# A change to a kernel

A Trainium2 kernel in raw Bass. Each change is traced through the code before it is run; then its result is given, and at the end why.

## The inputs

From the reference program:

~~~python
D_MODEL = 1024
BATCH = 1
SEQ = 2048
DEPTH = 1
GRID_W = 64
CTX_LEN = 256
MIX_W = D_MODEL
HEAD_DIM = 64
GDN_W = MIX_W // 2
HGRN_W = MIX_W - GDN_W
GDN_HEADS = GDN_W // HEAD_DIM
HGRN_HEADS = HGRN_W // HEAD_DIM
CONV_W = 3
CHUNK = 64
D_FF = 4 * D_MODEL
N_MOD = 6
EPS = 1e-6
LB_FLOOR = 1e-30
IN_SIZES = (3 * GDN_W, GDN_W, 4 * GDN_HEADS, HGRN_W, HGRN_W, HGRN_W, HGRN_W, HGRN_W)
N_IN = 4 * GDN_W + 4 * GDN_HEADS + 5 * HGRN_W
kernel_name = 'hybrid_gdn_hgrn2_prefix_dit'
_drawn_inputs = setup_inputs
def setup_inputs(seed: int = 0) -> dict:
    key = jax.random.key(seed)
    ks = jax.random.split(key, 20)
    nrm = lambda k, shape, s: jax.random.normal(k, shape, jnp.float32) * s
    x = nrm(ks[0], (BATCH, SEQ, D_MODEL), 1.0)
    c = nrm(ks[1], (BATCH, D_MODEL), 1.0)
    ctx = nrm(ks[2], (BATCH, CTX_LEN, D_MODEL), 1.0)
    c_ctx = nrm(ks[3], (D_MODEL,), 1.0)
    w_mod = nrm(ks[4], (DEPTH, D_MODEL, N_MOD * D_MODEL), D_MODEL ** -0.5)
    b_mod = nrm(ks[5], (DEPTH, N_MOD * D_MODEL), 0.02)
    norm1_g = 1.0 + nrm(ks[6], (DEPTH, D_MODEL), 0.05)
    norm2_g = 1.0 + nrm(ks[7], (DEPTH, D_MODEL), 0.05)
    w_in = nrm(ks[8], (DEPTH, D_MODEL, N_IN), D_MODEL ** -0.5)
    conv_w = nrm(ks[9], (DEPTH, CONV_W, 3 * GDN_W), CONV_W ** -0.5)
    a_log = jnp.log(jax.random.uniform(ks[10], (DEPTH, 2, GDN_HEADS), jnp.float32, 1.0, 16.0))
    dt_bias = jnp.log(jnp.expm1(jax.random.uniform(ks[11], (DEPTH, 2, GDN_HEADS), jnp.float32, 1e-3, 1e-1)))
    gdn_norm_g = 1.0 + nrm(ks[12], (DEPTH, HEAD_DIM), 0.05)
    hgrn_norm_g = 1.0 + nrm(ks[13], (DEPTH, HEAD_DIM), 0.05)
    lb_logits = nrm(ks[14], (DEPTH, 2, HGRN_W), 0.5)
    w_out = nrm(ks[15], (DEPTH, MIX_W, D_MODEL), MIX_W ** -0.5)
    w_mlp1 = nrm(ks[16], (DEPTH, D_MODEL, D_FF), D_MODEL ** -0.5)
    w_mlp2 = nrm(ks[17], (DEPTH, D_FF, D_MODEL), D_FF ** -0.5)
    final_g = 1.0 + nrm(ks[18], (D_MODEL,), 0.05)
    return {'x': x, 'c': c, 'ctx': ctx, 'c_ctx': c_ctx, 'w_mod': w_mod, 'b_mod': b_mod,
            'norm1_g': norm1_g, 'norm2_g': norm2_g, 'w_in': w_in, 'conv_w': conv_w,
            'a_log': a_log, 'dt_bias': dt_bias, 'gdn_norm_g': gdn_norm_g, 'hgrn_norm_g': hgrn_norm_g,
            'lb_logits': lb_logits, 'w_out': w_out, 'w_mlp1': w_mlp1, 'w_mlp2': w_mlp2, 'final_g': final_g}
def setup_inputs(seed=0):
    import zlib
    import numpy as np
    out = dict(_drawn_inputs(seed))
    spreads = {}
    factors = {'ctx': 6.992, 'c_ctx': 5.646, 'gdn_norm_g': 3.738, 'hgrn_norm_g': 4.815}
    for name, (base, spread) in spreads.items():
        noise = np.random.default_rng([zlib.crc32(name.encode()), seed]).standard_normal(out[name].shape)
        drawn = base * np.exp(spread * noise) if base else spread * noise
        out[name] = __import__('jax').numpy.asarray(drawn.astype(out[name].dtype))
    for name, factor in factors.items():
        out[name] = (out[name] * factor).astype(out[name].dtype)
    return out
~~~

## The kernel

This version passes the check below. Parts that the changes do not touch are left out, as marked.

~~~python
from contextlib import ExitStack
import numpy as np
import concourse.bass as bass
from concourse import mybir
from concourse.alu_op_type import AluOpType as ALU
F32 = mybir.dt.float32
F32R = mybir.dt.float32r
I32 = mybir.dt.int32
ACT = mybir.ActivationFunctionType
AX_X = mybir.AxisListType.X
ds = bass.ds
P = 128
D = 1024
KT = D // P
SEQ, CTX = 2048, 256
TOK = CTX + SEQ
HD = 64
HEADS = 8
PAIRS = HEADS // 2
GRID_W = 64
ROWS = SEQ // GRID_W
CH = 64
NCH = TOK // CH
CCH = CTX // CH
# ... lines 25 to 29 left out
TB = 512
# ... lines 31 to 33 left out
V_BMOD, V_G1, V_G2, V_GF, V_CONV, V_LB, V_GDN, V_HGRN, V_END = 0, 48, 56, 64, 72, 108, 116, 117, 118
# ... lines 35 to 38 left out
def constants():
# ... lines 40 to 46 left out
    u, w, back = r % CH, c % CH, c // CH == 1
# ... lines 48 to 50 left out
    for k, s in enumerate((2, 4, 8, 16, 32)):
        blk = u // (2 * s) == w // (2 * s)
# ... lines 53 to 64 left out
def prime(eng, *sems):
    for s in sems:
        eng.sem_inc(s, 1)
def phase_mod(nc, e):
    with ExitStack() as ctx:
        def sb(n, s, dt=F32):
            return ctx.enter_context(nc.sbuf_tensor(n, s, dt))
        def sem(n):
            return ctx.enter_context(nc.semaphore(n))
# ... lines 74 to 195 left out
def phase_norm(nc, e):
    with ExitStack() as ctx:
        def sb(n, s, dt=F32):
            return ctx.enter_context(nc.sbuf_tensor(n, s, dt))
        def sem(n):
            return ctx.enter_context(nc.semaphore(n))
# ... lines 202 to 204 left out
        rt = sb("n_rt", [P, TB])
# ... lines 206 to 209 left out
        sq_ready, sq_used, sum_ready = sem("n_sq_ready"), sem("n_sq_used"), sem("n_sum")
        root_ready, inv_ready, ht_ready, hi_ready, full_ready, lo_ready = (
# ... lines 212 to 217 left out
        with nc.Block() as block:
            @block.sync
            def _(sp):
                def one(b, i, n, g0, s0):
                    if i is not None:
                        sp.wait_ge(x_turned, b * KT)
                    src = e.ctx[0] if i is None else e.x[0][ds(i * TB, TB), :]
# ... lines 225 to 246 left out
            def _(act):
                prime(act, xt_out)
                def one(b, i, n, g0, s0):
# ... lines 250 to 255 left out
                    if i is not None:
                        act.wait_ge(xt_ready, (b + 1) * KT)
                        act.dma_start(e.xT[:, :, ds(i * TB, TB)].rearrange("k p t -> p k t"), xt[:, :, :]).then_inc(xt_out, 16)
# ... lines 259 to 261 left out
                    nc.scalar.activation(rt[:, 0:n], pq[:, 0:n], ACT.Sqrt, bias=e.eps[:, :], scale=1.0 / D).then_inc(root_ready, 1)
                    for k in range(KT):
                        act.wait_ge(ht_ready, b * KT + (k + 1))
                        off = 0 if i is None else i * TB + CTX
                        nc.scalar.activation(e.h_hi[:, k, ds(off, n)], ht[:, k % 2, 0:n], ACT.Identity,
                                             bias=e.mod[:, s0 + k:s0 + k + 1],
                                             scale=e.gain[:, g0 + k:g0 + k + 1]).then_inc(hi_ready, 1)
                blocks(act, one)
            @block.vector
            def _(dve):
                def one(b, i, n, g0, s0):
                    for k in range(KT):
# ... lines 274 to 276 left out
                        dve.tensor_tensor(sq[:, k % 2, 0:n], xt[:, k, 0:n], xt[:, k, 0:n], ALU.mult).then_inc(sq_ready, 1)
                    dve.wait_ge(root_ready, b + 1)
                    dve.reciprocal(rt[:, 0:n], rt[:, 0:n]).then_inc(inv_ready, 1)
                    dve.wait_ge(inv_ready, b + 1)
                    off = 0 if i is None else i * TB + CTX
                    def parts(k):
                        dve.wait_ge(hi_ready, b * KT + (k + 1))
                        dve.tensor_scalar(ht[:, k % 2, 0:n], ht[:, k % 2, 0:n], e.gain[:, g0 + k:g0 + k + 1],
                                          e.mod[:, s0 + k:s0 + k + 1], ALU.mult, ALU.add).then_inc(full_ready, 1)
                        dve.wait_ge(full_ready, b * KT + (k + 1))
                        dve.tensor_tensor(e.h_lo[:, k, ds(off, n)], ht[:, k % 2, 0:n],
                                          e.h_hi[:, k, ds(off, n)].bitcast(F32), ALU.subtract).then_inc(lo_ready, 1)
                    for k in range(KT):
                        if i is not None or k >= 2:
                            dve.wait_ge(lo_ready, b * KT + (k - 1))
                        dve.tensor_tensor(ht[:, k % 2, 0:n], xt[:, k, 0:n], rt[:, 0:n], ALU.mult).then_inc(ht_ready, 1)
                        if k:
                            parts(k - 1)
                    parts(KT - 1)
                blocks(dve, one)
KINDS = [("q", 0, True), ("k", 512, True), ("v", 1024, True), ("ga", 1536, False),
         ("hq", 2080, False), ("hff", 2592, True), ("hfb", 3104, True), ("hv", 3616, True), ("gb", 4128, False)]
AB_COL, AB_W = 2048, 4 * HEADS
TILES = 4
PW = TOK + 4
def phase_project(nc, e):
    with ExitStack() as ctx:
        def sb(n, s, dt=F32):
            return ctx.enter_context(nc.sbuf_tensor(n, s, dt))
        def sem(n):
            return ctx.enter_context(nc.semaphore(n))
# ... lines 308 to 315 stand in the diff
        pg = ctx.enter_context(nc.psum_tensor("p_pg", [P, 5, 512], F32))
        pn = ctx.enter_context(nc.psum_tensor("p_pn", [P, 3, 512], F32))
# ... lines 318 to 349 stand in the diff
                    b.mul += 2 * TILES
                b.acty += n * TILES
# ... lines 352 to 375 stand in the diff
        with nc.Block() as block:
            @block.sync
            def _(sp):
                sp.dma_start(raw[:, 0, :, 0:AB_W], win[:, :, AB_COL:AB_COL + AB_W]).then_inc(w_in[0], 16)
                sp.dma_start(raw[:, 1], win[:, :, 0:P]).then_inc(w_in[1], 16)
# ... lines 381 to 387 stand in the diff
                    if j == 0:
                        for d in range(2):
                            r = src[row + 8 * d:row + 8 * d + 8, 0:TOK]
# ... lines 391 to 408 stand in the diff
                            step = {"ga": 2 * P + AB_W, "gb": 0}.get(kind, 2 * P)
                            nxt = i * step + (col + (u + 2) * P) if step else col + (u + 2) * P
                            src = win[:, :, ds(nxt, P)]
# ... lines 412 to 428 stand in the diff
                        for j, (w, h) in enumerate(((whi, e.h_hi), (whi, e.h_lo), (wlo, e.h_hi))):
                            last = nc.tensor.matmul(pg[0:m, bank, 0:n], w[:, q, k, 0:m], h[:, k, hoff:hoff + n],
                                                    start=(k == 0 and j == 0), stop=(k == KT - 1 and j == 2))
                    last.then_inc(group_full, 1)
# ... lines 433 to 467 stand in the diff
                        act.wait_ge(group_full, groups)
                    nc.scalar.activation(whi[:, q, :, 0:m], raw[:, q, :, 0:m], ACT.Copy).then_inc(w_hi, 1)
                split(0, 16, None, AB_W)
# ... lines 471 to 486 stand in the diff
                    with act.Fori(0, TILES // 2) as i:
                        for u in range(2):
                            t = b.tile + u
                            q = (t + 1) % 2
# ... lines 491 to 564 stand in the diff
                dve.wait_ge(ab_d, 1)
                dve.wait_ge(ab_a, 8)
                dve.tensor_tensor(g, g, m, ALU.add).then_inc(ab_d, 1)
                dve.wait_ge(ab_d, 2)
                dve.tensor_scalar(g, g, e.nexpa[:, :], None, ALU.mult).then_inc(ab_d, 1)
                dve.wait_ge(ab_d, 3)
                dve.memset(m, 1.0).then_inc(ab_d, 1)
# ... lines 572 to 658 stand in the diff
    return n0 * per + c if i is None else i * per + (n0 * per + c)
def phase_gdn(nc, e):
    with nc.cleanup_on_exit(), ExitStack() as ctx:
        def sb(n, s, dt=F32):
            return ctx.enter_context(nc.sbuf_tensor(n, s, dt))
        def sem(n):
            return nc.alloc_semaphore(name=n)
        W = [2, PAIRS, CH]
        msk = sb("g_msk", [P, K_PAIR + 1 - K_INCL, P])
        rows = sb("g_rows", [72, 8, P])
        colq = sb("g_colq", [P, 5, NCH, 2, PAIRS])
        glq = sb("g_glq", [P, NCH, 2, 2, 2])
        kqa, kqvb = sb("g_kqa", [P, 2, 2, PAIRS, CH]), sb("g_kqvb", [P, 2, 3, PAIRS, CH])
        grow = sb("g_grow", [P, *W])
        cola, colb, glb = sb("g_cola", [P, 3, 2, PAIRS]), sb("g_colb", [P, 2, 2, PAIRS]), sb("g_glb", [P, 2, PAIRS])
        dd, ee, ei, c1, c1e, c2 = (sb("g_" + n, [P, *W]) for n in ("dd", "ee", "ei", "c1", "c1e", "c2"))
        nn, nn2, tt, tt2, ttb, am, amb = (sb("g_" + n, [P, *W]) for n in ("nn", "nn2", "tt", "tt2", "ttb", "am", "amb"))
# ... lines 676 to 698 left out
        def blocks(k):
            return msk[:, k - K_INCL:k - K_INCL + 2, :].rearrange("p (o k) (w t) -> p o (k w) t", o=1, t=CH).to_broadcast([P, *W])
        def col(t):
            return t.unsqueeze(3).to_broadcast([P, *W])
        def steps(eng, first, body):
            first()
            body(None, 0, True, False, True)
            with eng.Fori(0, NCH - 2) as i:
                body(i, 1, True, True, True)
            body(None, NCH - 1, True, True, False)
# ... lines 709 to 713 left out
        with nc.Block() as block:
            @block.sync
            def _(sp):
# ... lines 717 to 723 left out
                def load_kqa(i, n):
                    for g in range(2):
                        src = e.skqv[:, ds(chunks(i, n)[g], 1), 0:2 * PAIRS]
                        sp.dma_start(kqa[:, g].rearrange("p (c j) a t -> p c (j a t)", c=1),
                                     src.rearrange("p c j t -> p c (j t)")).then_inc(kqa_in, 16)
                def load_kqvb(i, n):
                    for g in range(2):
                        src = e.skqv[:, ds(chunks(i, n)[g], 1)]
                        sp.dma_start(kqvb[:, g].rearrange("p (c j) a t -> p c (j a t)", c=1),
                                     src.rearrange("p c j t -> p c (j t)")).then_inc(kqvb_in, 16)
                def store(i, m):
                    sp.wait_ge(o_ready, at(i, m, 1, 2))
                    for g in range(2):
                        sp.dma_start(e.so[g][ds(chunks(i, m)[g], 1)].rearrange("c p a d -> (c p) a d"), o[:, g]).then_inc(o_out, 16)
                def first():
                    j = 0
                    for src in (e.sgam, e.sbeta):
                        for d in range(2):
                            for a in range(2):
                                c0 = d * CCH + a * (NCH // 2)
# ... lines 744 to 1149 left out
def phase_hgrn_context(nc, e):
    with ExitStack() as ctx:
        def sb(n, s, dt=F32):
            return ctx.enter_context(nc.sbuf_tensor(n, s, dt))
        def sem(n):
            return ctx.enter_context(nc.semaphore(n))
# ... lines 1156 to 1220 left out
        def sb(n, s, dt=F32):
            return ctx.enter_context(nc.sbuf_tensor(n, s, dt))
        def sem(n):
            return nc.alloc_semaphore(name=n)
# ... lines 1225 to 1241 left out
        py = ctx.enter_context(nc.psum_tensor("b_py", [P, PAIRS, C2], F32))
# ... lines 1243 to 1647 left out
        def sb(n, s, dt=F32):
            return ctx.enter_context(nc.sbuf_tensor(n, s, dt))
        def sem(n):
            return ctx.enter_context(nc.semaphore(n))
# ... lines 1652 to 1654 left out
        o, sq, rt = (sb("s_" + n, [P, 2, PAIRS, C2]) for n in ("o", "sq", "rt"))
        yb, gb = sb("s_yb", [P, PAIRS, SEQ]), sb("s_gb", [P, PAIRS, SEQ])
        gate_in, gated, stored = sem("s_gate_in"), sem("s_gated"), sem("s_stored")
        ps = ctx.enter_context(nc.psum_tensor("s_ps", [P, 2, PAIRS, C2], F32))
        pn = ctx.enter_context(nc.psum_tensor("s_pn", [P, 2, PAIRS, C2], F32))
        load = [sem("s_load0"), sem("s_load1")]
        fwd, bwd, full, o_sum, squared, normed, root, inv, done = (
            sem("s_" + n) for n in ("fwd", "bwd", "full", "o", "sq", "nrm", "root", "inv", "done"))
# ... lines 1663 to 1690 left out
            def sums(pe, c):
                pe.wait_ge(squared, c + 1)
                if c >= 2:
                    pe.wait_ge(root, c - 1)
                nc.tensor.matmul(pn[:, c % 2], e.onebd, sq[:, c % 2], start=True, stop=True).then_inc(normed, 1)
# ... lines 1696 to 1759 left out
        def sb(n, s, dt=F32):
            return ctx.enter_context(nc.sbuf_tensor(n, s, dt))
        def sem(n):
            return ctx.enter_context(nc.semaphore(n))
# ... lines 1764 to 1766 left out
        ga, y = sb("y_ga", [P, 2, PAIRS, TB]), sb("y_y", [P, 2, PAIRS, TB])
# ... lines 1768 to 1770 left out
        added, squared, summed, root, inv, scaled, turned, gated = (
            sem("y_" + n) for n in ("add", "sq", "sum", "root", "inv", "scaled", "turned", "gated"))
# ... lines 1773 to 1840 left out
        def sb(n, s, dt=F32):
            return ctx.enter_context(nc.sbuf_tensor(n, s, dt))
        def sem(n):
            return ctx.enter_context(nc.semaphore("o_" + n))
# ... lines 1845 to 1847 left out
        raw = sb("o_raw", [P, 2, KT, P])
        w_hi, w_lo = sb("o_w_hi", [P, 2, KT, P], F32R), sb("o_w_lo", [P, 2, KT, P], F32R)
        ring = sb("o_ring", [P, 2, BT])
        tmp = sb("o_tmp", [P, 4, TB])
        rt = sb("o_rt", [P, H, TB])
        pg = ctx.enter_context(nc.psum_tensor("o_pg", [P, 4, TB], F32))
        pn = ctx.enter_context(nc.psum_tensor("o_pn", [P, H, TB], F32))
        pt = ctx.enter_context(nc.psum_tensor("o_pt", [P, 2, TB], F32))
        w_in, ring_in, out_st = ([sem(n + "0"), sem(n + "1")] for n in ("w_in", "ring_in", "out_st"))
# ... lines 1857 to 1859 left out
        sq_ready, sq_used, sq_summed, root, inv = sem("sq"), sem("sq_used"), sem("sq_summed"), sem("root"), sem("inv")
# ... lines 1861 to 1943 left out
                def sums(n):
                    for h in range(H):
                        pe.wait_ge(sq_used, n + 2 * KT - 1 + h)
                        nc.tensor.matmul(pn[:, h, :], e.ones, rt[:, h, :], start=True, stop=True).then_inc(sq_summed, 1)
# ... lines 1948 to 1996 left out
                def split(u, p, in_no):
                    act.wait_ge(w_in[p], in_no)
                    if not isinstance(u, int) or u >= 2:
                        act.wait_ge(product, 2 * u - 2)
                    nc.scalar.activation(w_hi[:, p], raw[:, p], ACT.Copy).then_inc(w_hi_ready, 1)
# ... lines 2002 to 2058 left out
                def split(u, p):
                    dve.wait_ge(w_hi_ready, u + 1)
                    dve.tensor_tensor(w_lo[:, p], raw[:, p], w_hi[:, p].bitcast(F32), ALU.subtract).then_inc(w_lo_ready, 1)
# ... lines 2062 to 2133 left out
    e.w_in, e.conv_w, e.a_log, e.dt_bias, e.lb_logits = (a[n] for n in ("w_in", "conv_w", "a_log", "dt_bias", "lb_logits"))
# ... lines 2135 to 2139 left out
        def sb(n, s, dt=F32):
            return ctx.enter_context(nc.sbuf_tensor(n, s, dt))
        e.xT = dram("xT", [KT, P, SEQ])
        e.skqv = dram("kqv", [P, NCH + CCH, 3 * PAIRS, CH])
        e.sga, e.sgb = dram("ga", [PAIRS, P, SEQ]), dram("gb", [PAIRS, P, SEQ])
        e.shq, e.shqr, e.shv = dram("hq", [PAIRS, P, SEQ]), dram("hqr", [PAIRS, P, SEQ]), dram("hv", [PAIRS, P, TOK])
        e.shf, e.shk = dram("hf", [HEADS, P, TOK]), dram("hk", [HEADS, P, TOK])
# ... lines 2147 to 2150 left out
        e.ident, e.ones, e.onebd = e.cst[:, K_ID, :], e.cst[:, K_ONE, :], e.cst[:, K_BD, :]
        e.cols, e.mod, e.gain = sb("cols", [P, V_END]), sb("mod", [P, 64]), sb("gain", [P, 24])
        e.lbf, e.onemlb = sb("lbf", [P, 8]), sb("onemlb", [P, 8])
        e.eps, e.eps64 = sb("eps", [P, 1]), sb("eps64", [P, 1])
        e.dtb, e.nexpa = sb("dtb", [AB_W, 1]), sb("nexpa", [AB_W, 1])
# ... lines 2156 to 2178 left out
~~~

## The check

Each version is built for the chip and then run in the instruction-level simulator with its race detector on. The run must end, and the outputs must be finite and agree with the reference within bounds. A version can fail by a data race, a semaphore race, a deadlock, NaN or inf, wrong values, a read of memory that it has not written, or a refusal by the build. The simulator fills memory that was never written with NaN and refuses most reads of bytes that still belong to an earlier tile.

## Change 1, to the kernel above

~~~diff
--- before.py
+++ after.py
@@ -308,8 +308,7 @@
         raw = sb("p_raw", [P, 2, KT, P])
         whi = sb("p_whi", [P, 2, KT, P], F32R)
         wlo = sb("p_wlo", [P, 2, KT, P], F32R)
-        prow = sb("p_row", [P, PW])
-        yrow = sb("p_y", [P, TOK])
+        yrow = [sb("p_y%d" % u, [P, TOK]) for u in range(2)]
         srow = sb("p_s", [P, TOK])
         rt = sb("p_rt", [P, 2, TB])
         par = sb("p_par", [P, 4])
@@ -318,32 +317,38 @@
         w_in = [sem("p_w_in0"), sem("p_w_in1")]
         w_hi, w_lo = sem("p_w_hi"), sem("p_w_lo")
         group_full, group_free = sem("p_full"), sem("p_free")
-        par_ready, conv_a, conv_done, y_ready, y_out = sem("p_par_ready"), sem("p_conv_a"), sem("p_conv"), sem("p_yr"), sem("p_yout")
+        par_ready, begun, conv_a = sem("p_par_ready"), sem("p_begun"), sem("p_conv_a")
+        y_ready = [sem("p_yr%d" % u) for u in range(2)]
+        y_out = [sem("p_yout%d" % u) for u in range(2)]
         act_y, sq_ready, ss_done, root_ready, inv_ready, mul_done = (
             sem("p_acty"), sem("p_sq"), sem("p_ss"), sem("p_root"), sem("p_inv"), sem("p_mul"))
+        ab_out = sem("p_ab_out")
         ab_a, ab_d = sem("p_ab_a"), sem("p_ab_d")
         win = e.w_in[0].rearrange("(k p) n -> p k n", p=P)
         def blocks_of(has_ctx):
             out = [(0, CTX, 0, 1, None)] if has_ctx else []
             return out + [(b + 1, TB, CTX + TB * b, CTX + 2 + TB * b, b) for b in range(NB)]
+        FULL = blocks_of(True)
+        QKV, QK = 3 * TILES, 2 * TILES
+        pgf = pg[:, :, :].rearrange("p b t -> p (b t)")
+        def group_no(m, j):
+            return 5 + 5 * m + j + 1
+        def bank_read(m, j):
+            return group_no(m, (0, 2, 3, 4, 4)[j])
+        def tap(m, w):
+            return e.cols[:, V_CONV + w * QKV + m:V_CONV + w * QKV + m + 1]
         class Count:
             pass
         def walk(one_kind):
             b = Count()
-            b.tile, b.group, b.out, b.ready, b.conv, b.ss, b.acty, b.par, b.mul = 1, 5, 16 * 6, 0, 0, 0, 0, 0, 0
-            for kind, col, has in KINDS:
+            b.tile, b.group, b.out, b.ready, b.acty, b.par, b.mul = 1 + QKV, 5 + 5 * QKV, 64 * QKV // 2, QKV // 2, 5 * QKV, 0, 5 * QK
+            for kind, col, has in KINDS[3:]:
                 one_kind(kind, col, has, b)
                 n = len(blocks_of(has))
                 b.tile += TILES
                 b.group += n * TILES
-                b.out += 16 * TILES * {"q": 4, "k": 4, "v": 4, "hq": 2, "hff": 4, "hfb": 4}.get(kind, 1)
-                b.ready += TILES
-                if kind in ("q", "k", "v"):
-                    b.conv += 5 * TILES
-                    b.par += TILES
-                if kind in ("q", "k"):
-                    b.ss += 5 * TILES
-                    b.mul += 5 * TILES
+                b.out += 16 * TILES // 2 * {"hq": 2, "hff": 4, "hfb": 4}.get(kind, 1)
+                b.ready += TILES // 2
                 if kind in ("hff", "hfb"):
                     b.par += TILES
                 if kind in ("hq", "hff", "hfb"):
@@ -352,24 +357,16 @@
             return b
         def dst_of(kind, i, u):
             t = i * 2 + u
-            if kind in ("q", "k", "v"):
-                out = []
-                for h in range(2):
-                    d = e.skqv[u * HD:(u + 1) * HD, :, ds(i * 2 + ("kqv".index(kind) * PAIRS + h), 1), :]
-                    d = d.rearrange("p c o t -> o p c t")
-                    r = yrow[h * HD:(h + 1) * HD, :].rearrange("p (c t) -> p c t", t=CH)
-                    out += [(d[:, :, 0:NCH], r), (d[:, :, NCH:NCH + CCH], r[:, 0:CCH])]
-                return out
             if kind in ("ga", "gb"):
                 s = e.sga if kind == "ga" else e.sgb
-                return [(s[ds(t, 1), :, :], yrow[:, 0:SEQ])]
+                return [(s[ds(t, 1), :, :], yrow[u][:, 0:SEQ])]
             if kind == "hq":
-                return [(e.shq[ds(t, 1), :, :], yrow[:, 0:SEQ]), (e.shqr[ds(t, 1), :, :], srow[:, 0:SEQ])]
+                return [(e.shq[ds(t, 1), :, :], yrow[u][:, 0:SEQ]), (e.shqr[ds(t, 1), :, :], srow[:, 0:SEQ])]
             if kind == "hv":
-                return [(e.shv[ds(t, 1), :, :], yrow[:, :])]
+                return [(e.shv[ds(t, 1), :, :], yrow[u][:, :])]
             d = 0 if kind == "hff" else 1
             out = []
-            for s, row in ((e.shf, yrow), (e.shk, srow)):
+            for s, row in ((e.shf, yrow[u]), (e.shk, srow)):
                 for h in range(2):
                     out.append((s[ds(t * 2 + h, 1), d * HD:(d + 1) * HD, :], row[h * HD:(h + 1) * HD, :]))
             return out
@@ -381,7 +378,7 @@
                 sp.wait_ge(w_lo, 1)
                 sp.dma_start(raw[:, 0], win[:, :, P:2 * P]).then_inc(w_in[0], 16)
                 sp.wait_ge(ab_a, 5)
-                for j, (row, src) in enumerate(((16, yrow), (0, yrow), (8, prow))):
+                for j, (row, src) in enumerate(((16, yrow[0]), (0, yrow[0]), (8, yrow[1]))):
                     if j:
                         sp.wait_ge(ab_d, 3 + 3 * j)
                     r = src[row:row + (16 if j == 0 else 8), 0:TOK]
@@ -391,18 +388,33 @@
                             dst = e.sbeta[d].rearrange("c h t -> h c t")
                             rc = r.rearrange("h (c t) -> h c t", t=CH)
                             if d == 0:
-                                sp.dma_start(dst[:, 0:NCH], rc).then_inc(y_out, 16)
+                                sp.dma_start(dst[:, 0:NCH], rc).then_inc(ab_out, 16)
                             else:
-                                sp.dma_start(dst[:, CCH:NCH], rc[:, CCH:NCH]).then_inc(y_out, 16)
-                                sp.dma_start(dst[:, NCH:NCH + CCH], rc[:, 0:CCH]).then_inc(y_out, 16)
+                                sp.dma_start(dst[:, CCH:NCH], rc[:, CCH:NCH]).then_inc(ab_out, 16)
+                                sp.dma_start(dst[:, NCH:NCH + CCH], rc[:, 0:CCH]).then_inc(ab_out, 16)
                     else:
                         dst = e.sgam[j - 1].rearrange("c h t -> h c t")
                         rc = r.rearrange("h (c t) -> h c t", t=CH)
                         if j == 1:
-                            sp.dma_start(dst[:, 0:NCH], rc).then_inc(y_out, 16)
+                            sp.dma_start(dst[:, 0:NCH], rc).then_inc(ab_out, 16)
                         else:
-                            sp.dma_start(dst[:, CCH:NCH], rc[:, CCH:NCH]).then_inc(y_out, 16)
-                            sp.dma_start(dst[:, NCH:NCH + CCH], rc[:, 0:CCH]).then_inc(y_out, 16)
+                            sp.dma_start(dst[:, CCH:NCH], rc[:, CCH:NCH]).then_inc(ab_out, 16)
+                            sp.dma_start(dst[:, NCH:NCH + CCH], rc[:, 0:CCH]).then_inc(ab_out, 16)
+                def store(m):
+                    y = yrow[m % 2]
+                    sp.wait_ge(y_ready[m % 2], m // 2 + 1)
+                    k, t = divmod(m, TILES)
+                    for h in range(2):
+                        d = e.skqv[t % 2 * HD:(t % 2 + 1) * HD, :, t // 2 * 2 + (1, 0, 2)[k] * PAIRS + h, :]
+                        r = y[h * HD:(h + 1) * HD, :].rearrange("p (c t) -> p c t", t=CH)
+                        sp.dma_start(d[:, 0:NCH, :], r).then_inc(y_out[m % 2], 16)
+                        sp.dma_start(d[:, NCH:NCH + CCH, :], r[:, 0:CCH]).then_inc(y_out[m % 2], 16)
+                for m in range(QKV):
+                    sp.wait_ge(w_lo, m + 2)
+                    sp.dma_start(raw[:, (m + 1) % 2], win[:, :, (m + 2) * P:(m + 3) * P]).then_inc(w_in[(m + 1) % 2], 16)
+                    if m:
+                        store(m - 1)
+                store(QKV - 1)
                 def one_kind(kind, col, has, b):
                     with sp.Fori(0, TILES // 2) as i:
                         for u in range(2):
@@ -412,17 +424,16 @@
                             sp.wait_ge(w_lo, i * 2 + (b.tile + u + 1))
                             q = (b.tile + u) % 2
                             sp.dma_start(raw[:, q], src).then_inc(w_in[q], 16)
-                            sp.wait_ge(y_ready, i * 2 + (b.ready + u + 1))
+                            sp.wait_ge(y_ready[u], i + (b.ready + 1))
                             for dst, src in dst_of(kind, i, u):
-                                sp.dma_start(dst.rearrange("o p c t -> (o p) c t" if kind in ("q", "k", "v") else "o p t -> (o p) t"),
-                                             src).then_inc(y_out, 16)
+                                sp.dma_start(dst.rearrange("o p t -> (o p) t"), src).then_inc(y_out[u], 16)
                 last = walk(one_kind)
-                sp.wait_ge(y_out, last.out)
+                for u in range(2):
+                    sp.wait_ge(y_out[u], last.out)
                 sp.wait_ge(w_in[0], 16 * 20)
                 sp.wait_ge(w_in[1], 16 * 19)
             @block.tensor
             def _(pe):
-                prime(pe, ss_done)
                 def group(q, blk, m):
                     bank, n, hoff, _, _ = blk
                     for k in range(KT):
@@ -433,35 +444,41 @@
                 pe.wait_ge(w_lo, 1)
                 for blk in blocks_of(True):
                     group(0, blk, AB_W)
+                def sums(m, j):
+                    s = 5 * m + j
+                    pe.wait_ge(sq_ready, s + 1)
+                    if s >= 3:
+                        pe.wait_ge(root_ready, s - 2)
+                    _, w, at, _, _ = FULL[j]
+                    nc.tensor.matmul(pn[:, s % 3, 0:w], e.onebd, srow[:, at:at + w], start=True, stop=True).then_inc(ss_done, 1)
+                for m in range(QKV):
+                    pe.wait_ge(w_lo, m + 2)
+                    for j, blk in enumerate(FULL):
+                        pe.wait_ge(group_free, bank_read(m - 1, j) if m else j + 1)
+                        group((m + 1) % 2, blk, P)
+                        if j == 0 and 1 <= m <= QK:
+                            sums(m - 1, 3)
+                        if j == 1 and 1 <= m <= QK:
+                            sums(m - 1, 4)
+                        if j == 1 and m < QK:
+                            sums(m, 0)
+                        if j == 3 and m < QK:
+                            sums(m, 1)
+                        if j == 4 and m < QK:
+                            sums(m, 2)
                 def one_kind(kind, col, has, b):
                     bl = blocks_of(has)
                     n = len(bl)
-                    def sums(i, u, j):
-                        s = b.ss + 5 * u + j
-                        pe.wait_ge(sq_ready, i * 10 + (s + 1))
-                        pe.wait_ge(root_ready, i * 10 + (1 + (b.ss + 5 * u if j < 3 else s - 2)))
-                        w = bl[j][1]
-                        at = bl[j][2]
-                        nc.tensor.matmul(pn[:, j % 3, 0:w], e.onebd, srow[:, at:at + w],
-                                         start=True, stop=True).then_inc(ss_done, 1)
+                    late = 1 if kind == "ga" else 0
                     with pe.Fori(0, TILES // 2) as i:
                         for u in range(2):
                             pe.wait_ge(w_lo, i * 2 + (b.tile + u + 1))
                             for j, blk in enumerate(bl):
-                                pe.wait_ge(group_free, i * (2 * n) + (b.group + u * n + j - n + 1))
+                                pe.wait_ge(group_free, i * (2 * n) + (b.group + u * n + j - n + 1 + (late if j < 3 else 0)))
                                 group((b.tile + u) % 2, blk, P)
-                                if kind in ("q", "k") and j >= 2:
-                                    if j == 2:
-                                        sums(i, u, 0)
-                                    else:
-                                        sums(i, u, j - 2)
-                            if kind in ("q", "k"):
-                                sums(i, u, 3)
-                                sums(i, u, 4)
                 walk(one_kind)
             @block.scalar
             def _(act):
-                prime(act, root_ready)
                 def split(q, n_in, groups, m=P):
                     act.wait_ge(w_in[q], n_in)
                     if groups is not None:
@@ -471,16 +488,69 @@
                 split(1, 16, None)
                 for j, (bank, n, hoff, _, _) in enumerate(blocks_of(True)):
                     act.wait_ge(group_full, j + 1)
-                    nc.scalar.activation(prow[0:AB_W, hoff:hoff + n], pg[0:AB_W, bank, 0:n], ACT.Identity, bias=e.dtb[:, :])
-                    nc.scalar.activation(yrow[0:AB_W, hoff:hoff + n], pg[0:AB_W, bank, 0:n], ACT.Sigmoid).then_inc(group_free, 1)
+                    nc.scalar.activation(yrow[1][0:AB_W, hoff:hoff + n], pg[0:AB_W, bank, 0:n], ACT.Identity, bias=e.dtb[:, :])
+                    nc.scalar.activation(yrow[0][0:AB_W, hoff:hoff + n], pg[0:AB_W, bank, 0:n], ACT.Sigmoid).then_inc(group_free, 1)
                 act.wait_ge(group_free, 5)
                 act.sem_inc(ab_a, 5)
                 z = srow[0:AB_W, :]
-                nc.scalar.activation(z, prow[0:AB_W, 0:TOK], ACT.Abs).then_inc(ab_a, 1)
+                nc.scalar.activation(z, yrow[1][0:AB_W, :], ACT.Abs).then_inc(ab_a, 1)
                 act.wait_ge(ab_a, 6)
                 nc.scalar.activation(z, z, ACT.Exp, scale=-1.0).then_inc(ab_a, 1)
                 act.wait_ge(ab_a, 7)
                 nc.scalar.activation(z, z, ACT.Ln, bias=e.ones[0:AB_W, 0:1]).then_inc(ab_a, 1)
+                def begin(m, j):
+                    bank, w, at, _, _ = FULL[j]
+                    act.wait_ge(group_full, group_no(m, j))
+                    if j == 0:
+                        if m < 2:
+                            act.wait_ge(ab_out, 16 * 6)
+                        else:
+                            act.wait_ge(y_out[m % 2], 64 * (m // 2))
+                    nc.scalar.activation(yrow[m % 2][:, at:at + w], pg[:, bank, 0:w], ACT.Copy, scale=tap(m, 1)).then_inc(begun, 1)
+                def silu(m, j):
+                    _, w, at, _, _ = FULL[j]
+                    y = yrow[m % 2][:, at:at + w]
+                    act.wait_ge(group_free, group_no(m, j))
+                    nc.scalar.activation(y, y, ACT.Silu).then_inc(act_y, 1)
+                    if m < QK:
+                        act.wait_ge(act_y, 5 * m + j + 1)
+                        if m:
+                            act.wait_ge(ss_done, 5 * (m - 1) + j + 1)
+                        nc.scalar.activation(srow[:, at:at + w], y, ACT.Square).then_inc(sq_ready, 1)
+                def root(m, j):
+                    s = 5 * m + j
+                    w = FULL[j][1]
+                    act.wait_ge(ss_done, s + 1)
+                    if s >= 2:
+                        act.wait_ge(mul_done, s - 1)
+                    f = float(HD) if m < TILES else 1.0
+                    nc.scalar.activation(rt[:, s % 2, 0:w], pn[:, s % 3, 0:w], ACT.Sqrt,
+                                         bias=(e.eps64 if m < TILES else e.eps)[:, :], scale=f).then_inc(root_ready, 1)
+                for m in range(QKV):
+                    split(m % 2, 16 * ((m + 2) // 2 + 1), group_no(m, 0) - 1)
+                    begin(m, 0)
+                    if 1 <= m <= QK:
+                        root(m - 1, 3)
+                    silu(m, 0)
+                    begin(m, 1)
+                    if 1 <= m <= QK:
+                        root(m - 1, 4)
+                    if m < QK:
+                        root(m, 0)
+                    begin(m, 2)
+                    silu(m, 1)
+                    begin(m, 3)
+                    silu(m, 2)
+                    if m < QK:
+                        root(m, 1)
+                    begin(m, 4)
+                    if m < QK:
+                        root(m, 2)
+                    silu(m, 3)
+                    silu(m, 4)
+                    if m >= QK:
+                        act.wait_ge(act_y, 5 * m + 5)
+                        act.sem_inc(y_ready[m % 2], 1)
                 def one_kind(kind, col, has, b):
                     bl = blocks_of(has)
                     n = len(bl)
@@ -491,74 +561,45 @@
                             split(q, i * 16 + 16 * ((t + 1) // 2 + 1), i * (2 * n) + (b.group + u * n))
                             def full(j):
                                 act.wait_ge(group_full, i * (2 * n) + (b.group + u * n + j + 1))
-                            def silu(j):
-                                _, w, at, _, _ = bl[j]
-                                act.wait_ge(conv_done, i * 10 + (b.conv + 5 * u + j + 1 + 1))
-                                nc.scalar.activation(yrow[:, at:at + w], yrow[:, at:at + w], ACT.Silu).then_inc(act_y, 1)
-                            if kind in ("q", "k", "v"):
-                                for j, (bank, w, _, off, _) in enumerate(bl):
-                                    full(j)
-                                    if j == 0:
-                                        if b.conv or u:
-                                            act.wait_ge(conv_done, i * 10 + (b.conv + 5 * u + 1))
-                                        else:
-                                            act.wait_ge(conv_done, i * 10 + 1)
-                                            act.wait_ge(ab_d, 10)
-                                    nc.scalar.activation(prow[:, off:off + w], pg[:, bank, 0:w], ACT.Copy).then_inc(group_free, 1)
-                                    if j >= 2:
-                                        silu(j - 2)
-                                silu(3)
-                                silu(4)
-                            if kind in ("q", "k"):
-                                for j, (_, w, _, _, _) in enumerate(bl):
-                                    s = b.ss + 5 * u + j
-                                    act.wait_ge(ss_done, i * 10 + (s + 1 + 1))
-                                    act.wait_ge(mul_done, i * 10 + (1 + max(b.mul + 5 * u + j - 1, b.mul)))
-                                    f = float(HD) if kind == "q" else 1.0
-                                    nc.scalar.activation(rt[:, (5 * u + j) % 2, 0:w], pn[:, j % 3, 0:w], ACT.Sqrt,
-                                                         bias=(e.eps64 if kind == "q" else e.eps)[:, :], scale=f).then_inc(root_ready, 1)
-                            if kind not in ("q", "k", "v"):
-                                for j, (bank, w, at, _, lat) in enumerate(bl):
-                                    full(j)
-                                    if j == 0:
-                                        per = 16 * {"hq": 2, "hff": 4, "hfb": 4}.get(kind, 1)
-                                        act.wait_ge(y_out, i * (2 * per) + (b.out + u * per))
-                                    src = pg[:, bank, 0:w]
-                                    base = 0 if has else CTX
-                                    if lat is not None and kind in ("hq", "hff", "hfb", "hv"):
-                                        src = src.rearrange("p (r c) -> p r c", c=GRID_W)
-                                        def put(row, back=kind == "hfb"):
-                                            v = row[:, CTX - base:CTX - base + SEQ]
-                                            v = (v[:, ::-1] if back else v).rearrange("p (c r) -> p r c", r=ROWS)
-                                            return v[:, lat * (TB // GRID_W):(lat + 1) * (TB // GRID_W), :]
-                                    else:
-                                        def put(row):
-                                            return row[:, at - base:at - base + w]
-                                    f = {"ga": ACT.Silu, "hq": ACT.Silu, "hv": ACT.Copy}.get(kind, ACT.Sigmoid)
-                                    last = nc.scalar.activation(put(yrow), src, f)
-                                    if kind in ("hff", "hfb"):
-                                        last = nc.scalar.activation(put(srow), src, ACT.Sigmoid, scale=-1.0)
-                                    if kind == "hq":
-                                        last = nc.scalar.activation(put(srow, True), src, f)
-                                    last.then_inc(group_free, 1)
-                                act.wait_ge(group_free, i * (2 * n) + (b.group + (u + 1) * n))
-                                act.sem_inc(act_y, n)
-                                if kind in ("ga", "hv", "gb"):
-                                    act.sem_inc(y_ready, 1)
-                            elif kind == "v":
-                                act.wait_ge(act_y, i * 10 + (b.acty + 5 * u + 5))
-                                act.sem_inc(y_ready, 1)
+                            for j, (bank, w, at, _, lat) in enumerate(bl):
+                                full(j)
+                                if j == 0:
+                                    per = 16 * {"hq": 2, "hff": 4, "hfb": 4}.get(kind, 1)
+                                    act.wait_ge(y_out[u], i * per + b.out)
+                                    if kind in ("hq", "hff", "hfb"):
+                                        act.wait_ge(y_out[1 - u], i * per + (b.out + u * per))
+                                src = pg[:, bank, 0:w]
+                                base = 0 if has else CTX
+                                if lat is not None and kind in ("hq", "hff", "hfb", "hv"):
+                                    src = src.rearrange("p (r c) -> p r c", c=GRID_W)
+                                    def put(row, back=kind == "hfb"):
+                                        v = row[:, CTX - base:CTX - base + SEQ]
+                                        v = (v[:, ::-1] if back else v).rearrange("p (c r) -> p r c", r=ROWS)
+                                        return v[:, lat * (TB // GRID_W):(lat + 1) * (TB // GRID_W), :]
+                                else:
+                                    def put(row):
+                                        return row[:, at - base:at - base + w]
+                                f = {"ga": ACT.Silu, "hq": ACT.Silu, "hv": ACT.Copy}.get(kind, ACT.Sigmoid)
+                                last = nc.scalar.activation(put(yrow[u]), src, f)
+                                if kind in ("hff", "hfb"):
+                                    last = nc.scalar.activation(put(srow), src, ACT.Sigmoid, scale=-1.0)
+                                if kind == "hq":
+                                    last = nc.scalar.activation(put(srow, True), src, f)
+                                last.then_inc(group_free, 1)
+                            act.wait_ge(group_free, i * (2 * n) + (b.group + (u + 1) * n))
+                            act.sem_inc(act_y, n)
+                            if kind in ("ga", "hv", "gb"):
+                                act.sem_inc(y_ready[u], 1)
                 walk(one_kind)
             @block.vector
             def _(dve):
-                prime(dve, conv_done, mul_done)
                 def split(q, n, m=P):
                     dve.wait_ge(w_hi, n)
                     dve.tensor_tensor(wlo[:, q, :, 0:m], raw[:, q, :, 0:m], whi[:, q, :, 0:m].bitcast(F32),
                                       ALU.subtract).then_inc(w_lo, 1)
                 split(0, 1, AB_W)
                 split(1, 2)
-                g = prow[0:AB_W, 0:TOK]
+                g = yrow[1][0:AB_W, :]
                 m = srow[0:AB_W, :]
                 dve.wait_ge(ab_a, 6)
                 dve.tensor_scalar(g, g, 0.0, None, ALU.max).then_inc(ab_d, 1)
@@ -572,87 +613,73 @@
                 dve.wait_ge(ab_d, 4)
                 dve.memset(m[:, 0:TOK:CH], 0.0).then_inc(ab_d, 1)
                 dve.wait_ge(ab_d, 5)
-                dve.wait_ge(y_out, 16 * 3)
-                dve.tensor_tensor_scan(yrow[0:AB_W, :], m, g, 0.0, ALU.mult, ALU.add).then_inc(ab_d, 1)
+                dve.wait_ge(ab_out, 16 * 3)
+                dve.tensor_tensor_scan(yrow[0][0:AB_W, :], m, g, 0.0, ALU.mult, ALU.add).then_inc(ab_d, 1)
                 dve.wait_ge(ab_d, 6)
                 dve.memset(m[:, 0:TOK:CH], 1.0).then_inc(ab_d, 1)
                 dve.memset(m[:, CH - 1:TOK:CH], 0.0).then_inc(ab_d, 1)
                 dve.wait_ge(ab_d, 8)
                 dve.tensor_tensor_scan(g[:, ::-1], m[:, ::-1], g[:, ::-1], 0.0, ALU.mult, ALU.add).then_inc(ab_d, 1)
-                dve.wait_ge(y_out, 16 * 6)
-                for at in (0, CTX + 1, PW - 2):
-                    last = dve.memset(prow[:, at:at + 1], 0.0)
-                last.then_inc(ab_d, 1)
+                def conv(m, j):
+                    _, w, at, _, _ = FULL[j]
+                    y, s = yrow[m % 2], 5 * m + j
+                    c = j * TB
+                    lo, hi = (1 if j < 2 else 0), (w - 1 if j in (0, 4) else w)
+                    dve.wait_ge(begun, s + 1)
+                    dve.wait_ge(group_full, group_no(m, j + 1 if 1 <= j < 4 else j))
+                    dve.scalar_tensor_tensor(y[:, at + lo:at + w], pgf[:, c + lo - 1:c + w - 1], tap(m, 0), y[:, at + lo:at + w],
+                                             ALU.mult, ALU.add).then_inc(conv_a, 1)
+                    dve.wait_ge(conv_a, s + 1)
+                    dve.scalar_tensor_tensor(y[:, at:at + hi], pgf[:, c + 1:c + 1 + hi], tap(m, 2), y[:, at:at + hi],
+                                             ALU.mult, ALU.add).then_inc(group_free, 1)
+                def norm(m, j):
+                    _, w, at, _, _ = FULL[j]
+                    y, s = yrow[m % 2][:, at:at + w], 5 * m + j
+                    r = rt[:, s % 2, 0:w]
+                    dve.wait_ge(root_ready, s + 1)
+                    dve.reciprocal(r, r).then_inc(inv_ready, 1)
+                    dve.wait_ge(inv_ready, s + 1)
+                    dve.tensor_tensor(y, y, r, ALU.mult).then_inc(mul_done, 1)
+                for m in range(QKV):
+                    split(m % 2, m + 3)
+                    conv(m, 0)
+                    if 1 <= m <= QK:
+                        norm(m - 1, 3)
+                        norm(m - 1, 4)
+                        dve.wait_ge(mul_done, 5 * m)
+                        dve.sem_inc(y_ready[(m - 1) % 2], 1)
+                    if m < QK:
+                        norm(m, 0)
+                    conv(m, 1)
+                    conv(m, 2)
+                    if m < QK:
+                        norm(m, 1)
+                    conv(m, 3)
+                    conv(m, 4)
+                    if m < QK:
+                        norm(m, 2)
                 def one_kind(kind, col, has, b):
-                    bl = blocks_of(has)
-                    n = len(bl)
                     with dve.Fori(0, TILES // 2) as i:
                         for u in range(2):
                             t = b.tile + u
                             split((t + 1) % 2, i * 2 + (t + 2))
                             tile = i * 2 + u
-                            if kind in ("q", "k", "v"):
-                                c0 = V_CONV + 4 * "qkv".index(kind)
-                                if b.conv or u:
-                                    dve.wait_ge(conv_done, i * 10 + (b.conv + 5 * u + 1))
-                                cw = e.cols[:, V_CONV:V_CONV + 36].rearrange("p (w t) -> p w t", w=3)
-                                dve.tensor_copy(par[:, 0:3].rearrange("p (w o) -> p w o", o=1),
-                                                cw[:, :, ds(tile + (c0 - V_CONV), 1)]).then_inc(par_ready, 1)
-                                dve.wait_ge(par_ready, i * 2 + (b.par + u + 1))
-                                dve.wait_ge(y_out, i * 128 + (b.out + 64 * u))
-                                def conv(j):
-                                    _, w, at, off, _ = bl[j]
-                                    last_needed = j + 1 if j in (1, 2, 3) else j
-                                    dve.wait_ge(group_free, i * (2 * n) + (b.group + u * n + last_needed + 1))
-                                    k = 2 * (b.conv + 5 * u + j)
-                                    y = yrow[:, at:at + w]
-                                    dve.tensor_scalar(y, prow[:, off:off + w], par[:, 1:2], None, ALU.mult).then_inc(conv_a, 1)
-                                    dve.wait_ge(conv_a, i * 20 + (k + 1))
-                                    dve.scalar_tensor_tensor(y, prow[:, off - 1:off - 1 + w], par[:, 0:1], y, ALU.mult, ALU.add).then_inc(conv_a, 1)
-                                    dve.wait_ge(conv_a, i * 20 + (k + 2))
-                                    dve.scalar_tensor_tensor(y, prow[:, off + 1:off + 1 + w], par[:, 2:3], y, ALU.mult, ALU.add).then_inc(conv_done, 1)
-                                def square(j):
-                                    _, w, at, _, _ = bl[j]
-                                    dve.wait_ge(act_y, i * 10 + (b.acty + 5 * u + j + 1))
-                                    if b.ss or u:
-                                        dve.wait_ge(ss_done, i * 10 + (b.ss + 5 * u - 5 + j + 1 + 1))
-                                    else:
-                                        dve.wait_ge(ss_done, i * 10 + 1)
-                                    dve.tensor_tensor(srow[:, at:at + w], yrow[:, at:at + w], yrow[:, at:at + w], ALU.mult).then_inc(sq_ready, 1)
-                                for j in range(5):
-                                    conv(j)
-                                    if kind != "v" and j:
-                                        square(j - 1)
-                                if kind != "v":
-                                    square(4)
-                                    for j, (_, w, at, _, _) in enumerate(bl):
-                                        s = b.ss + 5 * u + j
-                                        r = rt[:, (5 * u + j) % 2, 0:w]
-                                        dve.wait_ge(root_ready, i * 10 + (s + 1 + 1))
-                                        dve.reciprocal(r, r).then_inc(inv_ready, 1)
-                                        dve.wait_ge(inv_ready, i * 10 + (s + 1))
-                                        last = dve.tensor_tensor(yrow[:, at:at + w], yrow[:, at:at + w], r, ALU.mult)
-                                        last.then_inc(mul_done, 1)
-                                    dve.wait_ge(mul_done, i * 10 + (b.ss + 5 * u + 5 + 1))
-                                    dve.sem_inc(y_ready, 1)
                             if kind in ("hff", "hfb"):
                                 c0 = 4 * (kind == "hfb")
-                                per = 64
-                                dve.wait_ge(y_out, i * (2 * per) + (b.out + u * per))
                                 dve.tensor_copy(par[:, 0:1], e.onemlb[:, ds(tile + c0, 1)])
                                 dve.tensor_copy(par[:, 1:2], e.lbf[:, ds(tile + c0, 1)]).then_inc(par_ready, 1)
                                 dve.wait_ge(par_ready, i * 2 + (b.par + u + 1))
                                 dve.wait_ge(act_y, i * 10 + (b.acty + 5 * u + 5))
-                                dve.tensor_scalar(yrow[:, :], yrow[:, :], par[:, 0:1], par[:, 1:2], ALU.mult, ALU.add).then_inc(mul_done, 1)
+                                dve.tensor_scalar(yrow[u][:, :], yrow[u][:, :], par[:, 0:1], par[:, 1:2], ALU.mult, ALU.add).then_inc(mul_done, 1)
                                 dve.tensor_scalar(srow[:, :], srow[:, :], par[:, 0:1], None, ALU.mult).then_inc(mul_done, 1)
-                                dve.wait_ge(mul_done, i * 4 + (b.mul + 2 * u + 2 + 1))
-                                dve.sem_inc(y_ready, 1)
+                                dve.wait_ge(mul_done, i * 4 + (b.mul + 2 * u + 2))
+                                dve.sem_inc(y_ready[u], 1)
                             if kind == "hq":
                                 dve.wait_ge(act_y, i * 8 + (b.acty + 4 * u + 4))
-                                for row in (yrow, srow):
+                                for row in (yrow[u], srow):
                                     dve.tensor_scalar(row[:, 0:SEQ], row[:, 0:SEQ], float(HD) ** -0.5, None, ALU.mult).then_inc(mul_done, 1)
-                                dve.wait_ge(mul_done, i * 4 + (b.mul + 2 * u + 2 + 1))
-                                dve.sem_inc(y_ready, 1)
+                                dve.wait_ge(mul_done, i * 4 + (b.mul + 2 * u + 2))
+                                dve.sem_inc(y_ready[u], 1)
                 walk(one_kind)
 Q_GAM, Q_CN, Q_BETA, Q_KDEC, Q_EG = range(5)
 def at(i, n0, per, c):
~~~

### Trace

1. Hunks in order.
   - Allocation: `prow` goes; `yrow` becomes two rows of `[P, TOK]`.
   - Semaphores: `conv_done` goes; `begun` and `ab_out` come; `y_ready` and `y_out` become pairs. `walk` covers `KINDS[3:]` with new start counts, and `dst_of` takes `yrow[u]`.
   - Sync: ab stores count on `ab_out`; q/k/v become an unrolled loop over 12 tiles with `store(m)`; the other kinds use `y_ready[u]`, `y_out[u]`.
   - Tensor: `sums` is interleaved with groups, with `pn` slot `s % 3`; `late` is added for "ga"; the prime goes.
   - Scalar: `begin`, `silu` with Square, `root`; a wait on the other row's stores is added for `srow`; the prime goes.
   - Vector: `conv` reads PSUM through `pgf`; `norm`; the primes, `par` taps and zero-column memsets go.

2. Space. `prow` took 2308*4 = 9232 bytes and the second row takes 2304*4 = 9216, so SBUF use falls. `pg` and `pn` still take 5 + 3 = 8 banks.

3. Convolution edges. Block 0 sits in bank 0, columns 0..255; blocks 1..4 fill flat columns 512j to 512j+511.
   - j=0: the left tap adds pgf[0:255] to y[1:256]; the right tap adds pgf[1:256] to y[0:255].
   - j=1: `lo`=1, so the left tap starts at pgf[512]; the right tap reads 513..1024, one column of bank 2.
   - j=2: left reads 1023..1534, right reads 1025..1536.
   - j=4: left 2047..2558, right 2049..2559, with `hi`=511.
   
   Does any tap touch unwritten columns 256..511 of bank 0? None does, and the context/latent boundary stays zero-padded as the old zero column made it. Tap column `V_CONV + w*12 + m` equals the old `(w t)` view.

4. Operand legality. `scalar_tensor_tensor` has one PSUM tensor, one SBUF tensor and a pointer scalar. The Trainium skill permits one PSUM tensor input on VectorE, and states that one instruction may read several banks. Output is fp32 in SBUF. `begin` uses Copy with a `[P,1]` scale and default bias; the skill says ACTIVATE takes pointer scales.

5. Does PE overwrite a bank still being read? Bank 1 is read by convs 1 and 2, bank 2 by 1..3, bank 3 by 2..4, bank 4 by 3 and 4. `bank_read` waits on convs (0,2,3,4,4), the last reader each time. `conv` itself waits `begun`, so the ACT read of that bank is earlier too. For m=0 the wait is `j + 1`, the ab read. At "ga", b.group=65: j=0 waits 65-4+1+1=63=`group_no(11, 2)`; j=1 waits 64; j=2 waits 65; j=3 waits 65. All match. At u=1 the j=0 wait is 67, a group already issued.

6. Do two engines increment `group_free` out of order? ACT gives 1..5 and waits 5 before any `begin`; DVE gives 6..65; ACT's `silu(11, 4)` waits 65 before "ga" increments. That closes it.

7. Weights. Load m brings tile m+2 into slot (m+1)%2 after `w_lo` m+2, which is tile m's split. ACT splits tile m+1 with `w_in[m%2]` at 16*((m+2)//2+1): m=0 gives 32 on slot 0, m=1 gives 32 on slot 1, m=2 gives 48. The overwritten `whi` slot was last read by tile m-1, covered by group 5+5m. At m=10 and 11 the columns are 1536 and 1664, ga tiles 0 and 1. `b.tile`=13 then continues: PE waits `w_lo` 14, DVE `w_hi` 15. Total loads 39: 20 even and 19 odd, matching the final waits.

8. Row reuse and DMA counts. Each store adds 64. `begin(m, 0)` waits `64 * (m // 2)`: m=2 waits 64, m=10 waits 320; "ga" waits 384 on each parity = 64*12/2. No two stores of one parity are in flight together, so partial DMA counts cannot satisfy a wait. For m<2, `ab_out` 96 covers 3+1+2 ab DMAs; the last is issued after `ab_d` 9, which is also the end of DVE's use of `srow` and `yrow[1]`. The removed tenth `ab_d` count has no waiter left.

9. Squares and norms. `srow` block (m,j) is rewritten after `ss_done` 5(m-1)+j+1. `pn` slot s%3 is rewritten after `root_ready` s-2, that is root s-3. `rt` slot s%2 is rewritten after `mul_done` s-1, norm s-2. All engines visit s in the same order. In-place rows: Silu waits its conv, Square waits Silu, the norm multiply follows through `sq_ready`, `ss_done`, `root_ready`. DVE's same-engine RAW through `conv_a` and `inv_ready` is waited, as the Trainium skill requires.

10. Deadlock, middle trip m=5. ACT: split, begin(5,0), root(4,3), which needs PE sums(4,3) after group(5,0); available. silu(5,0) needs conv(5,0), which DVE runs first. DVE then needs root(4,4): ACT passes begin(5,1); PE gives sums(4,4) after group(5,1). root(5,0) waits `mul_done` 24, norm(4,3), already passed. conv(5,1) needs group(5,2), which PE issues after sums(5,0), whose square precedes. conv(5,2) needs group(5,3), ahead of sums(5,1). conv(5,3) needs group(5,4) after sums(5,1), and square (5,1) precedes begin(5,3). root(5,2) needs sums(5,2) and norm(5,0); both reachable. SP's store(4) needs the DVE release in this trip, while tile 6 was loaded in SP trip 4. No cycle. m=0 skips the prior-tile items; m=8 finishes tile 7; m=11 ends with ACT's release.

11. `y_ready` has two writers. Parity 0: DVE for m=0..6, ACT for 8 and 10. ACT's m=8 increment follows `group_free` from DVE conv(8,4), later than DVE's release of tile 6. For parity 1, tile 7 is released before conv(8,1). Counts reach 6 each, `b.ready`=6. Across later kinds, `act_y` orders ACT before DVE, and `y_out` waits order DVE before ACT.

12. Later kinds. `mul_done` starts at 40 and `act_y` at 60, both unprimed and matching. `srow` for u=1 waits `y_out[0]` at i*per+b.out+per, the current even store; for u=0 it waits the previous odd store. `par` is rewritten only after `mul_done` of its last reader.

13. PSUM read against read. `conv(m, 2)`'s right tap reads one column of bank 3; `begin(m, 3)` reads all of bank 3. Both wait only for the group to be full, so nothing orders these two reads. The Trainium skill says ACT and DVE reads of one bank and quadrant in the same cycle collide on the chip. Both accesses are reads, so no value order is at stake in the simulator; whether its detector counts such a pair as a bank conflict is not shown. This remains possible, not certain.

14. Weighing. Counts, edges, reuse and ordering close. The riskiest access is conv's neighbouring-bank read against PE's rewrite, closed by `pe.wait_ge(group_free, bank_read(m - 1, j) if m else j + 1)`. The remaining doubt is the read-read overlap of step 13. The forecast is a pass.

Verdict before the run: it passes the check (chance of passing: 70 in 100).

### Result

The version failed with a data race.

~~~text
PsumBankConflict: PSUM bank conflict (core 0): DVE READ(p_pg) and the earlier Activation READ(p_pg) both use PSUM bank 2, partitions 0-31, and nothing orders them: the earlier instruction is Activation instruction #114 and engine DVE is only synchronized with Activation instructions through #113.
Prior Instruction I-4673 : ACT Activation wait:S[p_full]>=8 out=[dt.float32@p_y0_set+768:[[2304, 128], [1, 512]]] in=[dt.float32@p_pg_set+1024:[[2560, 128], [1, 512]], 0, dt.float32@cols_set+84:[[118, 128], [1, 1]], 0] func=ActivationFunctionType.Copy  update:S[p_begun]++1
Current Instruction I-5669 : DVE TensorScalarPtr wait:S[p_conv_a]>=2 out=[dt.float32@p_y0_set+256:[[2304, 128], [1, 512]]] in=[dt.float32@p_pg_set+513:[[2560, 128], [1, 512]], dt.float32@cols_set+96:[[118, 128], [1, 1]], dt.float32@p_y0_set+256:[[2304, 128], [1, 512]]] op0=AluOpType.mult reverse0=False op1=AluOpType.add reverse1=False apply_transpose=False is_tensor_scalar_addr=False is_scalar_tensor_tensor=True is_tensor_tensor_scan=False negate_second_output=False  update:S[p_free]++1
~~~

## Trying a fix

Step 13 found this. The message is its pattern one block earlier: I-4673 is `begin(0, 2)` (`p_full` 8), I-5669 `conv(0, 1)`'s right tap, elements 513 to 1024. DVE's wait on `begun` must cover the neighbour's read for j = 1, 2 and 3.

~~~diff
--- before.py
+++ after.py
@@ -626,5 +626,5 @@
                     c = j * TB
                     lo, hi = (1 if j < 2 else 0), (w - 1 if j in (0, 4) else w)
-                    dve.wait_ge(begun, s + 1)
+                    dve.wait_ge(begun, s + (2 if 1 <= j < 4 else 1))
                     dve.wait_ge(group_full, group_no(m, j + 1 if 1 <= j < 4 else j))
                     dve.scalar_tensor_tensor(y[:, at + lo:at + w], pgf[:, c + lo - 1:c + w - 1], tap(m, 0), y[:, at + lo:at + w],
~~~

For j = 1, 2 and 3, conv now follows ACT's read of both banks that its right tap touches; all three boundaries close. The new risk is a cycle, but ACT issues `begin(m, j + 1)` before `silu(m, j)` each time. `root(m, 0)` and `root(m, 1)` stand before those begins and need only earlier convs and norms. No count or space changes. A fault hidden in the later kinds remains possible, but their counts close. Chance of passing: 88 in 100.

The patched version passed the check.

The pass confirms that the `begun` wait closes the three boundaries; the patched version was not run on a chip. It is a cure, with more order than needed: the left tap, which stays in banks j-1 and j, now waits too and loses its possible overlap with `begin(m, j + 1)`. A wait before the right tap would suffice. "need only earlier convs and norms" is false: each root also waits for PE's sums through `ss_done`.

## Why change 1 failed

The rule that decides the case comes from the message and from the rule that step 13 stated: two engines may not use one PSUM bank and quadrant unordered, reads included. On a chip such reads, when they overlap, raise `PSUM_COLLISION` and return wrong data. This kernel on a chip: not run. Before the change only ScalarE read `pg` here; DVE's taps read `prow` in SBUF.

The trace in hindsight. Step 13 found the kind of pair and wrote "nothing orders these two reads". It then let it go because "no value order is at stake in the simulator". That weighed the pair by values, although the rule it had just stated counts read against read as a collision. It left open whether the detector counts such a pair; the message shows that it does.

Step 13 took j=2; the first pair is j=1, where step 3 had already noted "one column of bank 2".

Step 5's "`conv` itself waits `begun`, so the ACT read of that bank is earlier too" holds for the bank that PE rewrites, since the last `conv` to read each bank waits for a `begun` count that covers it. In the failing version it did not cover bank j+1 at the right tap of block j for j = 1, 2 and 3. Step 14's claim that ordering closes was false, and it named the wrong riskiest access. The patched version passed, so the check shows no second fault.

To carry over. When a change makes a second engine access PSUM directly, list the banks and quadrants of each operand, including a single column spilled into the next bank, and require that waits order its access before or after the other engine's access to the same bank and quadrant, read against read included.
